# A change to a kernel

A Trainium2 kernel in Tile. Each change is traced through the code before it is run; then its result is given, and at the end why.

## The inputs

From the reference program:

~~~python
D_MODEL = 2048
BATCH = 1
SEQ = 512
DEPTH = 1
D_MIX = D_MODEL
D_FOURIER = D_MIX // 2
N_FOURIER_GROUPS = 4
FOURIER_GROUP = D_FOURIER // N_FOURIER_GROUPS
D_MLSTM = D_MIX - D_FOURIER
N_MLSTM_HEADS = 4
HEAD_V = D_MLSTM // N_MLSTM_HEADS
HEAD_QK = HEAD_V // 2
D_QK = N_MLSTM_HEADS * HEAD_QK
N_GATES = 4 * N_MLSTM_HEADS
D_IN = D_FOURIER + 2 * D_QK + 2 * D_MLSTM + N_GATES
CHUNK = 64
D_FF = 5632
CONV_W = 3
N_MOD = 6
EPS = 1e-6
M_INIT = -1e30
kernel_name = "hybrid_fnet_mlstm_convffn_adaln_block"
_drawn_inputs = setup_inputs
def setup_inputs(seed: int = 0) -> dict:
    key = jax.random.key(seed)
    ks = jax.random.split(key, 20)
    f32 = jnp.float32
    H = N_MLSTM_HEADS
    x = jax.random.normal(ks[0], (BATCH, SEQ, D_MODEL), f32)
    c = jax.random.normal(ks[1], (BATCH, D_MODEL), f32)
    w_ada = jax.random.normal(ks[2], (D_MODEL, N_MOD * D_MODEL), f32) * (0.5 * D_MODEL ** -0.5)
    b_ada = 0.02 * jax.random.normal(ks[3], (N_MOD * D_MODEL,), f32)
    norm1_w = 1.0 + 0.02 * jax.random.normal(ks[4], (D_MODEL,), f32)
    w_in = jax.random.normal(ks[5], (D_MODEL, D_IN), f32) * (D_MODEL ** -0.5)
    bi_f = -1.0 + 0.1 * jax.random.normal(ks[6], (H,), f32)
    bf_f = jnp.linspace(3.0, 6.0, H, dtype=f32) + 0.1 * jax.random.normal(ks[7], (H,), f32)
    bi_b = -1.0 + 0.1 * jax.random.normal(ks[8], (H,), f32)
    bf_b = jnp.linspace(3.0, 6.0, H, dtype=f32) + 0.1 * jax.random.normal(ks[9], (H,), f32)
    b_gates = jnp.concatenate([bi_f, bf_f, bi_b, bf_b])
    mlstm_norm_w = 1.0 + 0.02 * jax.random.normal(ks[10], (D_MLSTM,), f32)
    w_out = jax.random.normal(ks[11], (D_MIX, D_MODEL), f32) * (D_MIX ** -0.5)
    norm2_w = 1.0 + 0.02 * jax.random.normal(ks[12], (D_MODEL,), f32)
    w_up = jax.random.normal(ks[13], (D_MODEL, 2 * D_FF), f32) * (D_MODEL ** -0.5)
    w_conv = jax.random.normal(ks[14], (CONV_W, 2 * D_FF), f32) * (CONV_W ** -0.5)
    b_conv = 0.02 * jax.random.normal(ks[15], (2 * D_FF,), f32)
    w_down = jax.random.normal(ks[16], (D_FF, D_MODEL), f32) * (D_FF ** -0.5)
    norm_f_w = 1.0 + 0.02 * jax.random.normal(ks[17], (D_MODEL,), f32)
    return {"x": x, "c": c, "w_ada": w_ada, "b_ada": b_ada, "norm1_w": norm1_w,
            "w_in": w_in, "b_gates": b_gates, "mlstm_norm_w": mlstm_norm_w, "w_out": w_out,
            "norm2_w": norm2_w, "w_up": w_up, "w_conv": w_conv, "b_conv": b_conv,
            "w_down": w_down, "norm_f_w": norm_f_w}
def setup_inputs(seed=0):
    import zlib
    import numpy as np
    out = dict(_drawn_inputs(seed))
    spreads = {}
    factors = {'norm1_w': 8.0, 'mlstm_norm_w': 27.951, 'norm2_w': 8.0, 'b_conv': 8.0, 'norm_f_w': 8.182}
    for name, (base, spread) in spreads.items():
        noise = np.random.default_rng([zlib.crc32(name.encode()), seed]).standard_normal(out[name].shape)
        drawn = base * np.exp(spread * noise) if base else spread * noise
        out[name] = __import__('jax').numpy.asarray(drawn.astype(out[name].dtype))
    for name, factor in factors.items():
        out[name] = (out[name] * factor).astype(out[name].dtype)
    return out
~~~

## The kernel

This version passes the check below. Parts that the changes do not touch are left out, as marked.

~~~python
from contextlib import ExitStack
from functools import partial
import numpy as np
import concourse.bass as bass
import concourse.tile as tile
from concourse import mybir
from concourse._compat import with_exitstack
F32 = mybir.dt.float32
F32R = mybir.dt.float32r
I32 = mybir.dt.int32
AF = mybir.ActivationFunctionType
ALU = mybir.AluOpType
PSUM = bass.MemoryType.PSUM
P = 128
D = 2048
S = 512
KT = D // P
NH = 4
DK = 128
DV = 256
DFF = 5632
NF = DFF // P
EPS = 1e-6
NEG = -1e30
QSCALE = DK ** -0.5
KBLOCKS = [4, 4, 4, 4, 3]
NPLAIN = 6
# ... lines 28 to 33 stand in the diff
_o = 0
for _n, _w in (("bada", 96), ("n1", 16), ("n2", 16), ("nf", 16), ("bg", 1), ("mn", 8), ("c", 16)):
    VC[_n] = _o
    _o += _w
NVEC = _o
@with_exitstack
def block_kernel(ctx: ExitStack, tc: tile.TileContext, xT, vec, wada, wg, wqk, wv0, wvu,
                 wout, wup, wdown, cst, rmask, ftab, crow, cvec, outT):
    nc = tc.nc
    mm = nc.tensor.matmul
    const = ctx.enter_context(tc.tile_pool(name="const", bufs=1))
# ... lines 45 to 50 stand in the diff
    pX = px.enter_context(tc.tile_pool(name="pX", bufs=1, side="right"))
    mov = big.tile([P, 8 * 2048], F32R, name="mov")
    mov512 = mov.rearrange("p (i c) -> p i c", c=S)
    movt = mov.rearrange("p (t u h k c) -> p t u h k c", t=2, u=2, h=2, k=8)
    def T512(name, dt=F32):
        return tmp["p"].tile([P, S], dt, tag="t", name=name)
    vt = const.tile([P, NVEC], F32, name="vt")
    identr = const.tile([P, P], F32R, name="identr")
    ident = identr.bitcast(F32)
    def load_consts():
        nc.sync.dma_start(vt, vec)
        nc.scalar.activation(vcols("c", 0, KT), vcols("c", 0, KT), AF.Silu)
        ident0 = T512("ident0")
        nc.sync.dma_start(ident0[:, 0:P], cst[:, 0:P])
        nc.vector.tensor_copy(identr, ident0[:, 0:P])
    onesf = const.tile([P, P], F32, name="onesf")
    nc.vector.memset(onesf, 1.0)
# ... lines 68 to 72 left out
    S2 = const.tile([P, KT], F32, name="S2")
    A2 = const.tile([P, KT], F32, name="A2")
    G2 = const.tile([P, KT], F32, name="G2")
# ... lines 76 to 79 left out
    def raw_tile(src, w, name):
        r = wp.tile([P, 1024], F32, tag="raw", bufs=4, name=name)
        nc.sync.dma_start(r[:, :w], src)
        return r
    def split(src, w, name, into=None):
        if into is None:
            hi = wp.tile([P, 1024], F32R, tag="whi", name=name + "h")
            lo = wp.tile([P, 1024], F32R, tag="wlo", name=name + "l")
        else:
            hi, lo = into[:, 0:1024], into[:, 1024:2048]
        nc.scalar.activation(hi[:, :w], src, AF.Copy)
        nc.vector.tensor_tensor(lo[:, :w], src, hi[:, :w].bitcast(F32), op=ALU.subtract)
        return hi, lo
    def rsqrt_cols(dst, src, n, scale):
        v = tiny.tile([P, 8], F32, tag="rs_v", name="rs_v")
        y = tiny.tile([P, 8], F32, tag="rs_y", name="rs_y")
        z = tiny.tile([P, 8], F32, tag="rs_z", name="rs_z")
        v, y, z = v[:, :n], y[:, :n], z[:, :n]
        nc.vector.tensor_scalar(v, src, scale, EPS, op0=ALU.mult, op1=ALU.add)
        nc.vector.tensor_scalar(y.bitcast(I32), v.bitcast(I32), -0.5, float(0x5F3759DF), op0=ALU.mult, op1=ALU.add)
        for it in range(3):
            nc.vector.scalar_tensor_tensor(z, y, -0.5, y, op0=ALU.mult, op1=ALU.mult)
            nc.vector.tensor_tensor(z, z, v, op=ALU.mult)
            nc.vector.scalar_tensor_tensor(dst if it == 2 else y, z, 1.5, y, op0=ALU.add, op1=ALU.mult)
    def bcast_rows(ps, cols, put):
        dg = T512("dg")
        for j in range(cols.shape[1]):
            sl = slice(j * P, (j + 1) * P)
            nc.vector.tensor_scalar(dg[:, sl], ident, cols[:, j:j + 1], None, op0=ALU.mult)
            put(ps[:, sl], onesf, dg[:, sl], start=True, stop=True)
    ada = {"late": []}
    adaD = const.tile([P, 2, KT, 4], F32, name="adaD")
    def load_c(j):
        cr = T512("cr")
        nc.sync.dma_start(cr[0:1, :], crow[:, j * S:(j + 1) * S])
        return cr
    def silu_quarter(dst, ps, cr):
# ... lines 117 to 123 stand in the diff
            nc.vector.scalar_tensor_tensor(r, r, 1.0, sb, op0=ALU.mult, op1=ALU.mult, accum_out=part)
        else:
            ada["pool"] = nc.gpsimd.tensor_tensor(r, r, sb, op=ALU.mult)
            ada["late"].append((r, part))
            if w == S:
                ada_late(2)
    def ada_late(n):
        while len(ada["late"]) > n:
            r, part = ada["late"].pop(0)
            nc.scalar.activation(r, r, AF.Copy, accum_out=part)
    def ada_cols(dst, kind, mod, slot, k0, n, parts):
        ada_late(0)
        s = slice(k0, k0 + n)
        nc.vector.tensor_tensor(dst, adaD[:, slot, s, 0], adaD[:, slot, s, 1], op=ALU.add)
        for i in range(2, parts):
            nc.vector.tensor_tensor(dst, dst, adaD[:, slot, s, i], op=ALU.add)
        nc.vector.scalar_tensor_tensor(dst, dst, 0.0 if kind == "g" else 1.0, vcols("bada", mod * 16 + k0, n),
                                       op0=ALU.add, op1=ALU.add)
        if kind != "g":
            nc.vector.tensor_tensor(dst, dst, vcols(kind, k0, n), op=ALU.mult)
    bt = [None] * 16
    btl = [None] * 16
    def big_tiles(k):
        return mov512[:, k, :], mov512[:, KT + k, :]
    psm = ctx.enter_context(tc.tile_pool(name="psm", bufs=4, space=PSUM))
    pss = ctx.enter_context(tc.tile_pool(name="pss", bufs=4, space=PSUM))
    def side(name):
        return pss.tile([P, S], F32, tag="s", name=name)
    pa = ctx.enter_context(ExitStack())
    pst = pa.enter_context(ExitStack())
    pS = pst.enter_context(tc.tile_pool(name="pS", bufs=1))
    silb = pS.tile([P, D], F32, tag="silb", name="silb")
    ada.update(p=pS, n=8)
    o_t = [None] * 8
    def evac_o(ps, i):
        o_t[i] = pX.tile([P, S], F32, tag=f"x{8 + i}", name=f"o{i}")
        nc.scalar.activation(o_t[i], ps, AF.Copy)
    def evac_qk(ps, which, qk):
        hi, lo = qk[:, 2 * which, :], qk[:, 2 * which + 1, :]
        if which == 0:
            nc.scalar.activation(hi, ps, AF.Copy, scale=QSCALE)
            nc.vector.scalar_tensor_tensor(lo, ps, QSCALE, hi.bitcast(F32), op0=ALU.mult, op1=ALU.subtract)
        else:
            nc.scalar.activation(hi, ps, AF.Copy)
            nc.vector.tensor_tensor(lo, ps, hi.bitcast(F32), op=ALU.subtract)
    def evac_v(ps, t, v):
        nc.scalar.activation(v[:, 0, t, 0:DV], ps, AF.Copy)
        nc.vector.tensor_tensor(v[:, 1, t, 0:DV], ps, v[:, 0, t, 0:DV].bitcast(F32), op=ALU.subtract)
    def ones_cols(v):
        nc.vector.memset(v[:, 0, :, DV:258].bitcast(F32), 1.0)
        nc.vector.memset(v[:, 1, :, DV:258].bitcast(F32), 0.0)
    def kouter(pss_, wh, wl, k):
        for m, ps in enumerate(pss_):
            sl = slice(m * P, (m + 1) * P)
            mm(ps, wh[:, sl], bt[k], start=k == 0, stop=False)
            mm(ps, wh[:, sl], btl[k], start=False, stop=False)
            mm(ps, wl[:, sl], bt[k], start=False, stop=k == KT - 1)
# ... lines 181 to 187 stand in the diff
            for slot, (kind, m, dst) in enumerate(mods):
                for k in range(KT):
                    ada_unit(m, slot, k, u, S, sb, pool=shared)
                    if u == 3 and k == KT - 1:
                        ada_cols(dst, kind, m, slot, 0, KT, 4)
                    yield
    def pace(n):
        for _ in range(n):
            next(ada["g"], None)
    sideq = []
    def tick():
        while sideq:
            if next(sideq[0], None) is not None:
                return
            sideq.pop(0)
    def mtile(ps, src, korder, rh, rl, name, nk=KT):
        for _ in mtile_units(ps, src, korder, rh, rl, name, nk):
            pass
    def mtile_units(ps, src, korder, rh, rl, name, nk=KT, step=None):
        step = step or -(-nk // -(-nk // 8))
        for u0 in range(0, nk, step):
            n = min(step, nk - u0)
            r = raw_tile(src(u0, n), n * P, f"{name}_{u0}")
            wh, wl = split(r[:, :n * P], n * P, f"{name}_{u0}")
            for i in range(n):
                k = korder[u0 + i]
                sl = slice(i * P, (i + 1) * P)
                st, sp = u0 + i == 0, u0 + i == nk - 1
                mm(ps, wh[:, sl], rh[k], start=st, stop=False)
                mm(ps, wh[:, sl], rl[k], start=False, stop=False)
# ... lines 218 to 220 left out
            yield
    KORD = list(range(KT))
    def proj(i, name):
        ps = psm.tile([P, S], F32, tag="mm", name=name)
        mtile(ps, lambda u0, n: wqk[i, u0 // 8], KORD, bt, btl, name)
        pace(8)
# ... lines 227 to 230 left out
    def natural_unit(i, u, name):
        r = raw_tile(wvu[i, u], 1024, f"{name}_{u}")
        return split(r, 1024, f"{name}_{u}")
    def natural(i, name):
        bank = [psm.tile([P, S], F32, tag="mm", name=f"{name}{t}") for t in range(2)]
        acc = [bank[t // 2][:, t % 2 * DV:(t % 2 + 1) * DV] for t in range(4)]
        for u in range(4):
            wh, wl = natural_unit(i, u, name)
            if u == 0:
                for b in bank:
                    mm(b, zeros[:, 0:1].to_broadcast([P, P]), wh[:, 0:S], start=True, stop=False)
            for step, (t, k) in enumerate(token_order(4 * u, 4 * u + 4)):
                sw = slice((k - 4 * u) * DV, (k - 4 * u + 1) * DV)
                sl = slice(t * P, (t + 1) * P)
                mm(acc[t], bt[k][:, sl], wh[:, sw], start=False, stop=False)
                mm(acc[t], btl[k][:, sl], wh[:, sw], start=False, stop=False)
# ... lines 247 to 249 left out
            pace(4)
        return acc
    V0U = [0, 3, 6, 9, 12, 14, KT]
    def v0_unit(u):
        n = (V0U[u + 1] - V0U[u]) * 272
        r = raw_tile(wv0[:, V0U[u] * 272:V0U[u] * 272 + n], n, f"v0_{u}")
        return split(r[:, :n], n, f"v0_{u}")
    def natural_gates(first):
        acc = [psm.tile([P, S], F32, tag="mm", name=f"v0_{t}")[:, 0:272] for t in range(4)]
        for u in range(6):
            wh, wl = first[u] if u < len(first) else v0_unit(u)
            for t, k in token_order(V0U[u], V0U[u + 1]):
                sw = slice((k - V0U[u]) * 272, (k - V0U[u] + 1) * 272)
                sl = slice(t * P, (t + 1) * P)
                mm(acc[t], bt[k][:, sl], wh[:, sw], start=k == 0, stop=False)
                mm(acc[t], btl[k][:, sl], wh[:, sw], start=False, stop=False)
                mm(acc[t], bt[k][:, sl], wl[:, sw], start=False, stop=k == KT - 1)
            pace(3)
# ... lines 268 to 271 left out
    def load_x(k):
        x = (pS if 8 <= k < 13 else pX).tile([P, S], F32, tag=f"x{k}", name=f"x{k}")
        pinned(nc.sync.dma_start, x, xT[k])
        x_t.append(x)
    ssq1 = pS.tile([P, S], F32, tag="ssq", name="ssq1")
    def scale_tile(k):
# ... lines 278 to 294 left out
        else:
            sq = T512("sq")
# ... lines 297 to 306 left out
    g_ps = [side(f"g{i}") if i % 2 else psm.tile([P, S], F32, tag="mm", name=f"g{i}") for i in range(8)]
# ... lines 308 to 327 left out
    g_ps = [psm.tile([P, S], F32, tag="mm", name=f"h{i}") for i in range(4)] + [side("h4"), side("h5")]
# ... lines 329 to 337 left out
        raw = 0 < k < 13
# ... lines 339 to 360 left out
    bias = const.tile([P, 14], F32, name="bias")
# ... lines 362 to 387 left out
    pA = pa.enter_context(tc.tile_pool(name="pA", bufs=1))
    def G64(name):
        return pA.tile([P, 640], F32, tag="pb", bufs=8, name=name)[0:64, 0:S]
# ... lines 391 to 395 left out
        ada.update(p=pA, n=6)
        def unit(c, w, k, acc, first, pool):
            r = pA.tile([P, S], F32, tag="ar", bufs=ada["n"], name=f"wb{k}_{c}")[:, 0:w]
# ... lines 399 to 443 left out
    c2 = pA.tile([P, S], F32R, tag="c2", name="c2")
# ... lines 445 to 448 left out
        for dst, o in ((fr, 0), (ir, 64)):
# ... lines 450 to 452 left out
        nc.scalar.activation(e, e, AF.Exp, scale=-1.0)
# ... lines 454 to 478 left out
    def mlstm(h, qk, v, o):
        ph, pl = [], []
        for t in range(4):
# ... lines 482 to 486 left out
            hi = pA.tile([P, 640], F32R, tag="pb", bufs=8, name=f"ph{h}_{t}")
            lo = pA.tile([P, 640], F32R, tag="pb", bufs=8, name=f"pl{h}_{t}")
            ph.append(hi)
            pl.append(lo)
            for d in range(2):
                j0, j1 = (t * P, S) if d == 0 else (0, (t + 1) * P)
                w = j1 - j0
                dst = slice(0, w) if d == 0 else slice(640 - w, 640)
# ... lines 495 to 506 left out
        for j in range(4):
# ... lines 508 to 520 left out
            dn = tiny.tile([P, 2], F32, tag="dn", name="dn")
# ... lines 522 to 530 left out
            jk = tiny.tile([P, DV], F32, tag="jk", bufs=1, name="jk")
# ... lines 532 to 554 left out
    def gate_rows(acc):
# ... lines 556 to 563 left out
        rows = side("grows")
        mm(rows, grep, graw, start=True, stop=True)
# ... lines 566 to 576 left out
    for h in range(NH):
        qk_t = pA.tile([P, 4, S], F32R, tag="qk", name=f"qk{h}")
        v_t = pA.tile([P, 2, 4, 258], F32R, tag="v", name=f"v{h}")
        if h == 0:
            acc = natural_gates(v0_first)
            rows = gate_rows(acc)
# ... lines 583 to 603 left out
    def fourier_tables():
        th = pA.tile([P, 2048], F32R, tag="qk", name="th")
        tl = pA.tile([P, 2064], F32R, tag="v", name="tl")
        for o, w in ((0, 1024), (1024, 772)):
            r = raw_tile(ftab[:, o:o + w], w, f"ft{o}")
            nc.scalar.activation(th[:, o:o + w], r[:, :w], AF.Copy)
            nc.vector.tensor_tensor(tl[:, o:o + w], r[:, :w], th[:, o:o + w].bitcast(F32), op=ALU.subtract)
        ft.update(th=th, tl=tl)
        yield 1
    sideq.append(fourier_tables())
    def fourier(g, ufs):
        ub = []
        for t in range(2):
            uf = ufs[t]
            hi = pA.tile([P, 640], F32R, tag="pb", bufs=8, name="uh")
            lo = pA.tile([P, 640], F32R, tag="pb", bufs=8, name="ul")
            nc.scalar.activation(hi[:, :S], uf, AF.Copy)
            nc.vector.tensor_tensor(lo[:, :S], uf, hi[:, :S].bitcast(F32), op=ALU.subtract)
            ub.append((hi, lo))
        yield 1
        th, tl = ft["th"], ft["tl"]
        cs = []
        for dt in range(2):
            chi = pA.tile([P, 640], F32R, tag="pb", bufs=8, name="chi")
            clo = pA.tile([P, 640], F32R, tag="pb", bufs=8, name="clo")
            cv = [c[:, 0:516].rearrange("p (a k) -> p a k", a=2) for c in (chi, clo)]
            for c in cv:
                nc.vector.memset(c[:, :, 257:258].bitcast(F32), 0.0)
            for par, n in ((0, 129), (1, 128)):
                ps = side(f"F{g}_{dt}_{par}")
                sl = slice(par * DV + dt * P, par * DV + dt * P + P)
# ... lines 635 to 641 left out
                nc.scalar.activation(cv[0][:, :, par:257:2], pv, AF.Copy)
                nc.vector.tensor_tensor(cv[1][:, :, par:257:2], pv, cv[0][:, :, par:257:2].bitcast(F32), op=ALU.subtract)
            cs.append((chi, clo))
            yield 1
        out = []
        for n, (to, co) in enumerate(((256, 258), (0, 0), (128, 0))):
            ps = side(f"Y{g}_{n}")
# ... lines 649 to 654 left out
            out.append(ps)
        qs = T512("qs")
        nc.scalar.activation(qs[:, :258], out[0][:, :258], AF.Copy)
        for i, (f, b) in enumerate(((ALU.subtract, ALU.add), (ALU.add, ALU.subtract))):
# ... lines 659 to 662 left out
        yield 1
    for g in range(4):
        sideq.append(fourier(g, uf[g] or fold(g, natural(3 + g, f"un{g}"))))
    xa = [None] * 16
# ... lines 667 to 669 left out
    def mix_split(k):
        mh[k], ml[k] = (movt[:, :, k // 8, i, k % 8, :] for i in range(2))
        x = halves(mix[k])
        nc.scalar.activation(mh[k], x, AF.Copy)
        nc.vector.tensor_tensor(ml[k], x, mh[k].bitcast(F32), op=ALU.subtract)
    def load_xa(k):
        xa[k] = XA[k // 8][:, k % 8, :]
        nc.sync.dma_start(xa[k], xT[k])
    keep = ctx.enter_context(tc.tile_pool(name="keep", bufs=1, space=bass.MemoryType.DRAM))
    xkept = keep.tile([KT, P, S], F32, name="xkept")
    def wo_src(m):
        return lambda u0, n: wout[m, u0 // 8]
    def wo_tile(m):
        ps = psm.tile([P, S], F32, tag="mm", name=f"wo{m}")
        return ps, mtile_units(halves(ps), wo_src(m), KORD, mh, ml, f"wo{m}")
    while len(sideq) > 1:
        tick()
    for k in range(14):
        mix_split(k)
    first = [wo_tile(m) for m in range(4)]
    for _, g in first:
        next(g)
    while sideq:
        tick()
    mix_split(14)
    mix_split(15)
    px.close()
    px = ctx.enter_context(ExitStack())
    pX = px.enter_context(tc.tile_pool(name="pXA", bufs=1, side="right", reuse_waits="tile"))
    XA = [pX.tile([P, 8, S], F32, name=f"XA{u}") for u in range(2)]
    for k in range(3):
# ... lines 701 to 715 stand in the diff
            ps, g = wo_tile(m)
            for _ in g:
                pass
        if m + 3 < KT:
            load_xa(m + 3)
        pace(6)
        nc.vector.scalar_tensor_tensor(xa[m], ps, G1[:, m:m + 1], xa[m], op0=ALU.mult, op1=ALU.add)
# ... lines 723 to 743 stand in the diff
            wh, wl = ws[m][k // 8]
            sl = slice(k % 8 * P, (k % 8 + 1) * P)
# ... lines 746 to 834 stand in the diff
        wh, wl = w
        hi, lo = words[i]
        for k in range(nk):
            if k in steps:
                next(norm, None)
            sl = slice(off + k * P, off + (k + 1) * P)
            r = slice(at + k * 256, at + (k + 1) * 256)
            (partial(pinned, mm) if steps else mm)(ps, wh[:, sl], hi[:, r], start=start and k == 0, stop=False,
                                                   skip_group_check=not start)
            mm(ps, wh[:, sl], lo[:, r], start=False, stop=False, skip_group_check=not start)
            mm(ps, wl[:, sl], hi[:, r], start=False, stop=k == nk - 1, skip_group_check=not start)
    gkept = [keep.tile([2, 7, P, n * 256], F32, name=f"gkept{b}") for b, n in enumerate(KBLOCKS)]
    gplain = keep.tile([NPLAIN, 2, P, S], F32, name="gplain")
    kpairs = [(b, i) for b, n in enumerate(KBLOCKS) for i in range(n)]
    pr = ctx.enter_context(ExitStack())
# ... lines 850 to 858 stand in the diff
                nc.vector.tensor_tensor(dst, b, c[i0], op=ALU.add)
            else:
# ... lines 861 to 941 stand in the diff
    def part(b):
        return 1024 * (b % 2)
    def load_words(b):
        n = KBLOCKS[b] * 256
        for i in SEVEN:
            for h in range(2):
                nc.sync.dma_start(words[i][h][:, part(b):part(b) + n].bitcast(F32), gkept[b][h, i - 1])
    plain = [[slot(2 * i + h)[:, 1024:1024 + S] for i in range(NPLAIN)] for h in range(2)]
    def load_plain():
        for i in range(NPLAIN):
            for h in range(2):
                nc.sync.dma_start(plain[h][i].bitcast(F32), gplain[i, h])
    st = pR.tile([P, 8, 256], F32, tag="gst", name="spare")
    spare = [{i: st[:, 3 * j + n, :] for n, i in enumerate((1, 5, 6))} for j in range(2)]
    load_words(0)
    load_words(1)
    off = 0
    for b, nk in enumerate(KBLOCKS):
        w = 2 * nk * P
        for d in range(4):
            ws = weights([wdown[:, off + j * w:off + (j + 1) * w] for j in range(4)], w, f"dn{b}_{d}")
            off += 4 * w
            ps, c, rows = [{}, {}], [{}, {}], [None, None]
            for i, wt in zip(SEVEN, ws):
# ... lines 966 to 972 stand in the diff
                    product(a, i, wt, j * nk * P, nk, part(b), i in (1, 2, 5))
                    quarters(f"dn{b}_{m}", i, a, c[j], rows[j], nG2[:, m:m + 1], G2[:, m + 1:m + 2], spare[j])
            for j in range(2):
                for r in range(2):
                    nc.gpsimd.dma_start(xkept[4 * d + 2 * j + r], rows[j][r], accum_op=ALU.add)
        if b + 2 < len(KBLOCKS):
            load_words(b + 2)
        elif b + 2 == len(KBLOCKS):
            load_plain()
    pr.close()
    pz = ctx.enter_context(tc.tile_pool(name="pz", bufs=1, side="right", reuse_waits="tile"))
    xz = pz.tile([P, KT, S], F32, name="xz")
# ... lines 985 to 991 stand in the diff
        nc.scalar.activation(sq, x, AF.Square)
        if 0 < m < KT - 1:
            nc.gpsimd.tensor_tensor(ssq[:, t], ssq[:, t], sq, op=ALU.add)
        if m % 3 == 2:
            nc.scalar.activation(x, x, AF.Copy, scale=vcol("nf", m))
        return sqt
    def down(m, t=slice(0, S)):
        ps = psm.tile([P, S], F32, tag="mm", name=f"dz_{m}_{t.start}")[:, t]
        base = off + m * NPLAIN * P
        mtile(ps, lambda u0, n: wdown[:, base + u0 * P:base + (u0 + n) * P], list(range(NPLAIN)),
              [g[:, t] for g in plain[0]], [g[:, t] for g in plain[1]], f"dz_{m}_{t.start}", nk=NPLAIN)
        return ps
    for m in range(NWHOLE):
        ps = down(m)
        nc.vector.scalar_tensor_tensor(xa[m], ps, G2[:, m:m + 1], xa[m], op0=ALU.mult, op1=ALU.add)
        add_ssq(m, slice(0, S))
    for it, t in enumerate(TAIL):
        n = t.stop - t.start
        for m in range(NWHOLE, KT):
            ps = down(m, t)
            x = xa[m][:, t]
            nc.vector.scalar_tensor_tensor(x, ps, G2[:, m:m + 1], x, op0=ALU.mult, op1=ALU.add)
            sqt = add_ssq(m, t)
        rps = row_rstd(rstd_cols([ssq, sqt], t))
        rb = T512("rb")[:, t]
        nc.scalar.activation(rb, rps, AF.Copy)
        per = S // n
        for m in range(KT):
            if m % per == 0:
                y = T512("y")
            yt = y[:, m % per * n:(m % per + 1) * n]
            if m % 3 == 2:
                nc.gpsimd.tensor_tensor(yt, xa[m][:, t], rb, op=ALU.mult)
            else:
                nc.vector.scalar_tensor_tensor(yt, xa[m][:, t], vcol("nf", m), rps, op0=ALU.mult, op1=ALU.mult)
            if m % per == per - 1:
                eng = nc.sync if m // per % 2 == 0 or it == 0 else nc.scalar
                eng.dma_start(outT[m + 1 - per:m + 1, :, t].rearrange("m p t -> p m t"),
                              y.rearrange("p (m t) -> p m t", m=per) if per > 1 else y[:, None, 0:n])
def _tables():
    n = np.arange(256, dtype=np.float64)
    ke, ko = np.arange(0, 257, 2), np.arange(1, 256, 2)
    def ang(a, b, mod):
        r = np.outer(a, b) % mod
        return 2 * np.pi * r / mod
# ... lines 1037 to 1063 left out
def _pack(inp):
    f = lambda n: np.asarray(inp[n])
    C = np.ascontiguousarray
# ... lines 1067 to 1073 left out
    cvec = C(np.stack([cols(wc[0]), cols(wc[1]), cols(wc[2]), cols(f("b_conv"))], 1))
# ... lines 1075 to 1078 left out
    qk = lambda h: [t(q0 + h * P), t(k0 + h * P)]
    wg = C(wi[:, np.concatenate([t(o0, 1024)] + qk(0) + qk(1) + qk(2))]).reshape(KT, P, 1792)
    wqk = C(wi[:, np.concatenate(qk(3))].reshape(2, 8, P, 2, P).transpose(3, 0, 2, 1, 4)).reshape(2, 2, P, 1024)
# ... lines 1082 to 1087 left out
    rows = np.concatenate([t(1024, 1024)] + fr)
    wout = C(f("w_out")[rows].reshape(2, 8, P, KT, P).transpose(3, 0, 2, 1, 4)).reshape(KT, 2, P, 1024)
    wup = C(f("w_up").reshape(2, 8, P, 2 * NF, P).transpose(3, 0, 2, 1, 4)).reshape(2 * NF, 2, P, 1024)
# ... lines 1091 to 1102 left out
def kernel(**inputs):
# ... lines 1104 to 1109 left out
    outT = nc.dram_tensor("outT", (KT, P, S), F32, kind="ExternalOutput").ap()
# ... lines 1111 to 1113 left out
    got = np.asarray(r.results[0]["outT"])
    return np.ascontiguousarray(got.reshape(D, S).T)[None]
~~~

## The check

Each version is built for the chip and then run in the instruction-level simulator with its race detector on. The run must end, and the outputs must be finite and agree with the reference within bounds. A version can fail by a data race, a semaphore race, a deadlock, NaN or inf, wrong values, a read of memory that it has not written, or a refusal by the build. The simulator fills memory that was never written with NaN and refuses most reads of bytes that still belong to an earlier tile. Tile gives a tile its slot at its first write; tiles of one tag take their slots in the order in which the code first writes them, while other ready work may be reordered; a deadlock over slots is found when the kernel is built.

## Change 1, to the kernel above

~~~diff
--- before.py
+++ after.py
@@ -28,6 +28,7 @@
 FPLAIN = 2 * sum(KBLOCKS)
 SEVEN = (1, 2, 6, 5, 7, 3, 4)
 NWHOLE = 6
+EARLY = 3
 TAIL = [slice(0, 256), slice(256, 512)]
 HALVES = [slice(0, 256), slice(256, 512)]
 VC = {}
@@ -45,6 +46,7 @@
     big = ctx.enter_context(tc.tile_pool(name="big", bufs=1))
     wp = ctx.enter_context(tc.tile_pool(name="wp", bufs=3))
     tiny = ctx.enter_context(tc.tile_pool(name="tiny", bufs=4))
+    sbp = ctx.enter_context(tc.tile_pool(name="sbp", bufs=1))
     tmps = ctx.enter_context(ExitStack())
     tmp = {"p": tmps.enter_context(tc.tile_pool(name="tmp", bufs=6))}
     px = ctx.enter_context(ExitStack())
@@ -117,7 +119,10 @@
         mm(ps, onesf[0:1, :], cr[0:1, :], start=True, stop=True)
         nc.scalar.activation(dst, ps, AF.Silu)
     def ada_unit(mod, slot, k, u, w, sb, pool=None):
-        r = ada["p"].tile([P, w], F32, tag="ar", bufs=ada["n"], name=f"ad{mod}_{k}_{u}")
+        if "ring" in ada:
+            r = ada["ring"][k % 4]
+        else:
+            r = ada["p"].tile([P, w], F32, tag="ar", bufs=ada["n"], name=f"ad{mod}_{k}_{u}")
         nc.sync.dma_start(r, wada[mod, k, :, u * w:(u + 1) * w])
         part = adaD[:, slot, k, u:u + 1]
         if not ((k if w == S else u) % 2 if pool is None else pool):
@@ -181,7 +186,7 @@
     def ada_gen(mods, pool, n, shared=None):
         ada.update(p=pool, n=n)
         for u in range(4):
-            sb = pool.tile([P, S], F32, tag="sb", name=f"silu{u}")
+            sb = sbp.tile([P, S], F32, tag="sb", name=f"silu{u}")
             cq = side(f"cq{u}")
             bcast_rows(cq, vcols("c", 4 * u, 4), mm)
             nc.vector.tensor_copy(sb, cq)
@@ -701,15 +706,24 @@
         load_xa(k)
     for _, g in first:
         next(g, None)
-    def add_square(ssq, m, pool=False):
+    ada_late(0)
+    pa.close()
+    pC = ctx.enter_context(tc.tile_pool(name="pC", bufs=1, reuse_waits="tile"))
+    mov2 = pC.tile([P, 5 * 2048], F32R, name="mov2")
+    ring = pC.tile([P, 2048], F32, tag="m13", name="ring")
+    ada["ring"] = [ring[:, i * S:(i + 1) * S] for i in range(4)]
+    def slot(i):
+        return mov[:, i * 2048:(i + 1) * 2048] if i < 8 else mov2[:, (i - 8) * 2048:(i - 7) * 2048]
+    def add_square(ssq, m):
         sq = T512("sq")
         nc.scalar.activation(sq, xa[m], AF.Square)
         if ssq is None:
             return sq
         nc.vector.tensor_tensor(ssq, ssq, sq, op=ALU.add)
         return ssq
+    LAST = (13, 14, 15)
     ssq = None
-    for m in range(KT - 2):
+    for m in range(LAST[0]):
         if m < 4:
             ps = first[m][0]
         else:
@@ -723,21 +737,69 @@
         nc.sync.dma_start(xkept[m], xa[m])
         ssq = add_square(ssq, m)
     pace(4 * 64)
-    def held(i, name):
-        return pA.tile([P, 2048 + 16 * i], F32R, tag=("qk", "v")[i], name=name)
+    del ada["ring"]
     ws = {}
-    for m, into in ((14, held), (15, lambda i, name: None)):
-        ws[m] = [split(raw_tile(wout[m, u], 1024, f"wo{m}_{u}"), 1024, f"wo{m}_{u}", into(u, f"wh{m}_{u}"))
-                 for u in range(2)]
+    for m, into in zip(LAST, ((8, 9), (10, 11), (12, None))):
+        ws[m] = [split(raw_tile(wout[m, u], 1024, f"wo{m}_{u}"), 1024, f"wo{m}_{u}",
+                       into[u] and slot(into[u])) for u in range(2)]
+    cvt = pC.tile([P, 4, 2 * NF], F32, tag="cvt", name="cvt")
+    nc.sync.dma_start(cvt, cvec)
+    nc.vector.tensor_scalar(cvt[:, 0:3, 0:NF], cvt[:, 0:3, 0:NF], -1.0, None, op0=ALU.mult)
     sq = T512("sq")
     rb = T512("rb")
+    words = {1: (0, 1), 2: (2, 3), 3: (6, 7), 4: (4, 5), 5: (8, 9), 6: (10, 11)}
+    words = {i: tuple(slot(j) for j in w) for i, w in words.items()}
     def norm_half(t):
         rc = rstd_cols([ssq, sq], t, partial(pinned, mm))
         yield
         nc.vector.tensor_copy(rb[:, t], row_rstd(rc, partial(pinned, mm)))
         yield
+    def xblock(u, it):
+        return XA[u][:, :, HALVES[it]]
+    def blk(a):
+        return a.rearrange("p (k c) -> p k c", c=256)
+    GROUPS = [slice(0, 4), slice(4, 8)]
+    def words_of(i, b, sign, g):
+        hi, lo = (blk(w)[:, g] for w in words[i])
+        nc.scalar.activation(hi, b[:, g], AF.Copy, scale=sign)
+        nc.vector.scalar_tensor_tensor(lo, b[:, g], sign, hi.bitcast(F32), op0=ALU.mult, op1=ALU.subtract)
+    def norm2_group(u, it, g):
+        b = xblock(u, it)
+        nc.vector.tensor_tensor(b[:, g], b[:, g], rb[:, None, HALVES[it]].to_broadcast([P, 4, 256]), op=ALU.mult)
+        for k in range(8 * u + g.start, 8 * u + g.stop):
+            x = xa[k][:, HALVES[it]]
+            nc.scalar.activation(x, x, AF.Identity, scale=A2[:, k:k + 1], bias=S2[:, k:k + 1])
+    (b11, b12), (b21, b22) = ([xblock(u, it) for it in range(2)] for u in range(2))
+    def minus(dst, a, b, g):
+        nc.vector.tensor_tensor(dst[:, g], a[:, g], b[:, g], op=ALU.subtract)
+    def first_half():
+        for u, b in enumerate((b11, b21)):
+            for g in GROUPS:
+                norm2_group(u, 0, g)
+                words_of(1 + u, b, -1.0, g)
+    def second_half():
+        for g in GROUPS:
+            norm2_group(0, 1, g)
+            minus(b11, b12, b11, g)
+            words_of(5, b11, 1.0, g)
+        yield
+        for g in GROUPS:
+            norm2_group(1, 1, g)
+            minus(b12, b22, b12, g)
+            words_of(3, b22, -1.0, g)
+            minus(b22, b22, b11, g)
+            words_of(6, b22, 1.0, g)
+        yield
+        words[7] = (slot(12), pC.tile([P, 2048], F32R, tag="m13", name="m13"))
+        for g in GROUPS:
+            words_of(7, b12, -1.0, g)
+        for g in GROUPS:
+            minus(b21, b21, b22, g)
+            words_of(4, b21, 1.0, g)
+        yield
     norm = iter(())
-    for it, m in ((0, 14), (0, 15), (1, 15), (1, 14)):
+    half0 = None
+    for n, (it, m) in enumerate([(0, m) for m in LAST] + [(1, m) for m in reversed(LAST)]):
         t = HALVES[it]
         ps = psm.tile([P, S], F32, tag="mm", name=f"wo{m}_{it}")[:, t]
         for k in range(KT):
@@ -746,89 +808,64 @@
             pinned(mm, ps, wh[:, sl], mh[k][:, it], start=k == 0, stop=False)
             mm(ps, wh[:, sl], ml[k][:, it], start=False, stop=False)
             mm(ps, wl[:, sl], mh[k][:, it], start=False, stop=k == KT - 1)
-            if it and (m, k) in ((15, 5), (14, 1)):
-                next(norm, None)
+            if n == 3 and k in (4, 14):
+                next(norm)
+                if k == 14:
+                    first_half()
         x = xa[m][:, t]
         xc = T512("xc")[:, t]
         nc.vector.scalar_tensor_tensor(xc, ps, G1[:, m:m + 1], x, op0=ALU.mult, op1=ALU.add)
         nc.scalar.activation(x, xc, AF.Copy)
         nc.sync.dma_start(xkept[m, :, t], xc)
-        q = sq[:, t]
-        nc.scalar.activation(q, xc, AF.Square)
-        if (it, m) in ((0, 14), (1, 15)):
+        if n % 3 == 2:
+            nc.scalar.activation(sq[:, t], xc, AF.Square)
+            norm = norm_half(t)
+        else:
+            q = T512("sqa")[:, t]
+            nc.scalar.activation(q, xc, AF.Square)
             nc.vector.tensor_tensor(ssq[:, t], ssq[:, t], q, op=ALU.add)
-        if (it, m) == (0, 15):
-            norm = norm_half(t)
-    norm = norm_half(HALVES[1])
-    pa.close()
-    pC = ctx.enter_context(tc.tile_pool(name="pC", bufs=1, reuse_waits="tile"))
-    mov2 = pC.tile([P, 6 * 2048], F32R, name="mov2")
-    cvt = pC.tile([P, 4, 2 * NF], F32, tag="cvt", name="cvt")
-    nc.sync.dma_start(cvt, cvec)
-    nc.vector.tensor_scalar(cvt[:, 0:3, 0:NF], cvt[:, 0:3, 0:NF], -1.0, None, op0=ALU.mult)
-    def slot(i):
-        return mov[:, i * 2048:(i + 1) * 2048] if i < 8 else mov2[:, (i - 8) * 2048:(i - 7) * 2048]
-    words = {1: (0, 1), 2: (2, 3), 3: (6, 7), 4: (4, 5), 5: (8, 9), 6: (10, 11), 7: (12, 13)}
-    words = {i: tuple(slot(j) for j in w) for i, w in words.items()}
-    def xblock(u, it):
-        return XA[u][:, :, HALVES[it]]
-    def blk(a):
-        return a.rearrange("p (k c) -> p k c", c=256)
-    def words_of(i, b, sign):
-        hi, lo = (blk(w) for w in words[i])
-        nc.scalar.activation(hi, b, AF.Copy, scale=sign)
-        nc.vector.scalar_tensor_tensor(lo, b, sign, hi.bitcast(F32), op0=ALU.mult, op1=ALU.subtract)
-    def norm2_block(u, it):
-        b = xblock(u, it)
-        nc.vector.tensor_tensor(b, b, rb[:, None, HALVES[it]].to_broadcast([P, 8, 256]), op=ALU.mult)
-        for k in range(8 * u, 8 * u + 8):
-            x = xa[k][:, HALVES[it]]
-            nc.scalar.activation(x, x, AF.Identity, scale=A2[:, k:k + 1], bias=S2[:, k:k + 1])
-        return b
-    def second_half():
-        b12 = norm2_block(0, 1)
-        nc.vector.tensor_tensor(b11, b12, b11, op=ALU.subtract)
-        words_of(5, b11, 1.0)
-        b22 = norm2_block(1, 1)
-        words_of(3, b22, -1.0)
-        nc.vector.tensor_tensor(b12, b12, b22, op=ALU.subtract)
-        nc.vector.tensor_tensor(b22, b22, b11, op=ALU.subtract)
-        words_of(6, b22, 1.0)
-        words_of(7, b12, 1.0)
-        nc.vector.tensor_tensor(b21, b21, b22, op=ALU.subtract)
-        words_of(4, b21, 1.0)
-    b11 = norm2_block(0, 0)
-    words_of(1, b11, -1.0)
-    b21 = norm2_block(1, 0)
-    words_of(2, b21, -1.0)
-    nbank = [0]
-    def bank(name):
-        nbank[0] += 1
-        pool, tag = ((psm, "mm"), (pss, "s"))[nbank[0] % 2]
+    def bank(name, long=False):
+        pool, tag = (psm, "mm") if long else (pss, "s")
         return pool.tile([P, S], F32, tag=tag, name=name)[:, 0:256]
     rawp = {"p": None, "n": 0}
     def raw1024(name):
         rawp["n"] += 1
         if rawp["p"] is not None and rawp["n"] % 2:
-            return rawp["p"].tile([P, 1024], F32, tag="raw2", bufs=4, name=name)
+            return rawp["p"].tile([P, 1024], F32, tag="raw2", bufs=3, name=name)
         return wp.tile([P, 1024], F32, tag="raw", bufs=4, name=name)
+    def load(w, name, of, *more):
+        r = raw1024(name)[:, :w]
+        nc.sync.dma_start(r, of)
+        for o in more:
+            nc.gpsimd.dma_start(r, o, accum_op=ALU.add)
+        return r
+    def add(dst, a, b):
+        nc.vector.tensor_tensor(dst, a, b, op=ALU.add)
     def weights(srcs, w, name):
-        s11, s12, s21, s22 = srcs
-        def load(what, of):
-            r = raw1024(f"{name}{what}")[:, :w]
-            nc.sync.dma_start(r, of)
-            return r
-        a11, a12, a21, a22 = load("a", s11), load("b", s12), load("g", s21), load("d", s22)
+        a11, a12, a21, a22 = (load(w, f"{name}{c}", a) for c, a in zip("abgd", srcs))
         yield split(a11, w, f"{name}1")
         yield split(a12, w, f"{name}2")
         q5 = raw1024(f"{name}e")[:, :w]
-        nc.vector.tensor_tensor(q5, a21, a22, op=ALU.add)
-        nc.vector.tensor_tensor(a21, a21, a11, op=ALU.add)
-        nc.vector.tensor_tensor(a11, a11, q5, op=ALU.add)
+        add(q5, a21, a22)
+        add(a21, a21, a11)
+        add(a11, a11, q5)
         yield split(a11, w, f"{name}6")
         yield split(q5, w, f"{name}5")
         yield split(a21, w, f"{name}7")
-        nc.vector.tensor_tensor(a12, a12, a11, op=ALU.add)
+        add(a12, a12, a11)
+        yield split(a12, w, f"{name}3")
+        yield split(a22, w, f"{name}4")
+    def weights_early(srcs, w, name):
+        s11, s12, s21, s22 = srcs
+        yield split(load(w, f"{name}a", s11), w, f"{name}1")
+        yield split(load(w, f"{name}b", s12), w, f"{name}2")
+        yield split(load(w, f"{name}e", s21, s22), w, f"{name}5")
+        q7, a22, a12 = load(w, f"{name}g", s21, s11), load(w, f"{name}d", s22), load(w, f"{name}c", s12)
+        q6 = raw1024(f"{name}f")[:, :w]
+        add(q6, q7, a22)
+        yield split(q6, w, f"{name}6")
+        yield split(q7, w, f"{name}7")
+        add(a12, a12, q6)
         yield split(a12, w, f"{name}3")
         yield split(a22, w, f"{name}4")
     def product(ps, i, w, off, nk, at, start, steps=()):
@@ -850,9 +887,14 @@
     BANK = {1: "a", 2: "b", 6: "a", 5: "c", 7: "a", 3: "c", 4: "a"}
     def cv(i, ch):
         return cvt[:, i, ch:ch + 1]
-    def quarters(name, i, b, c, rows, g1=1.0, g2=1.0, spare=None):
+    def quarters(name, i, b, c, rows, g1=1.0, g2=1.0, spare=None, early=False):
         def copy(scale):
-            c[i] = spare[i] if spare else pC.tile([P, 256], F32, tag=f"c{i}", name=f"{name}c{i}")
+            if spare:
+                c[i] = spare[i]
+            elif i == 1:
+                c[i] = tiny.tile([P, 256], F32, tag="jk", bufs=1, name=f"{name}c1")
+            else:
+                c[i] = pR.tile([P, 256], F32, tag=f"c{i}", bufs=EARLY if i == 5 else 1, name=f"{name}c{i}")
             nc.scalar.activation(c[i], b, AF.Copy, scale=scale)
         def both(dst, i0, g):
             if isinstance(g, float):
@@ -861,81 +903,128 @@
                 nc.vector.scalar_tensor_tensor(dst, b, g, c[i0], op0=ALU.mult, op1=ALU.add)
         if i == 1 or i == 6:
             copy(g1)
+            if i == 6 and early:
+                nc.vector.tensor_tensor(c[6], c[6], c[5], op=ALU.add)
         elif i == 5:
             copy(g2)
+        elif i == 2 and early:
+            c[2] = pC.tile([P, 256], F32, tag="c2", bufs=EARLY, name=f"{name}c2")
+            both(c[2], 1, g1)
         elif i == 2:
             both(rows[0][:, 0:256], 1, g1)
         elif i == 7:
             both(rows[1][:, 256:S], 5, g2)
         elif i == 3:
             both(rows[0][:, 256:S], 6, g1)
+            if early:
+                nc.scalar.activation(rows[0][:, 0:256], c[2], AF.Copy)
         else:
             nc.scalar.activation(rows[1][:, 0:256], b, AF.Copy, scale=g2)
-    def up_tiles(f):
-        ws = weights([wup[ch, u] for ch in (f, NF + f) for u in range(2)], 1024, f"up{f}")
-        got, ps, c, rows = {}, {}, {}, None
-        for i in SEVEN if f else (1, 2, 5, 6, 7, 3, 4):
-            while i not in got:
-                got[SEVEN[len(got)]] = next(ws)
-            if BANK[i] not in ps:
-                ps[BANK[i]] = bank(f"up{f}{BANK[i]}")
-            if i == 2:
-                rows = [T512("cr") for _ in range(2)]
-            b = ps[BANK[i]]
-            product(b, i, got[i], 0, 8, 0, i in (1, 2, 5), {(0, 1): (4,), (0, 2): (4,)}.get((f, i), ()))
-            quarters(f"up{f}", i, b, c, rows)
+    class UpTile:
+        def __init__(self, f):
+            early = f < EARLY
+            self.f, self.name, self.early = f, f"up{f}", early
+            self.order = (1, 2, 5, 6, 7, 3, 4) if early else SEVEN
+            self.ws = (weights_early if early else weights)([wup[ch, u] for ch in (f, NF + f) for u in range(2)],
+                                                            1024, self.name)
+            self.got, self.ps, self.c, self.rows = {}, {}, {}, [None, None]
+        def words(self):
+            i = self.order[len(self.got)]
+            self.got[i] = next(self.ws)
+        def product(self, i, steps=()):
+            if BANK[i] not in self.ps or self.early and i == 3:
+                self.ps[BANK[i]] = bank(f"{self.name}{BANK[i]}{i}", i == 1)
+                start = True
+            else:
+                start = False
+            if i in (3 if self.early else 2, 7):
+                self.rows[i // 7] = T512("cr")
+            b = self.ps[BANK[i]]
+            product(b, i, self.got[i], 0, 8, 0, start, steps)
+            quarters(self.name, i, b, self.c, self.rows, early=self.early)
+        def post(self):
+            f, us = self.f, []
+            for half in range(2):
+                ch, r = half * NF + f, self.rows[half]
+                u = T512("u")
+                nc.scalar.activation(u, r, AF.Identity, bias=cv(3, ch), scale=cv(1, ch))
+                yield
+                nc.vector.scalar_tensor_tensor(u[:, 1:S], r[:, 0:S - 1], cv(0, ch), u[:, 1:S], op0=ALU.mult, op1=ALU.add)
+                nc.vector.scalar_tensor_tensor(u[:, 0:S - 1], r[:, 1:S], cv(2, ch), u[:, 0:S - 1], op0=ALU.mult,
+                                               op1=ALU.add)
+                us.append(u)
+                if half == 0:
+                    nc.scalar.activation(u, u, AF.Silu)
             yield
-        us = []
-        for half in range(2):
-            ch, r = half * NF + f, rows[half]
-            u = T512("u")
-            nc.scalar.activation(u, r, AF.Identity, bias=cv(3, ch), scale=cv(1, ch))
-            nc.vector.scalar_tensor_tensor(u[:, 1:S], r[:, 0:S - 1], cv(0, ch), u[:, 1:S], op0=ALU.mult, op1=ALU.add)
-            nc.vector.scalar_tensor_tensor(u[:, 0:S - 1], r[:, 1:S], cv(2, ch), u[:, 0:S - 1], op0=ALU.mult, op1=ALU.add)
-            us.append(u)
-        nc.scalar.activation(us[0], us[0], AF.Silu)
-        gate(f, *us)
-        yield
+            yield from gate(f, *us)
     gst = [None]
     def gate(f, a, v):
         if f >= FPLAIN:
             nc.vector.tensor_tensor(v, a, v, op=ALU.mult)
-            for i, w in enumerate(split(v, S, f"g{f}")):
-                nc.sync.dma_start(gplain[f - FPLAIN, i], w[:, :S].bitcast(F32))
+            hi = pR.tile([P, 1024], F32R, tag="gh", name=f"gh{f}")[:, 0:S]
+            nc.scalar.activation(hi, v, AF.Copy)
+            lo = v.bitcast(F32R)
+            nc.vector.tensor_tensor(lo, v, hi.bitcast(F32), op=ALU.subtract)
+            for i, w in enumerate((hi, lo)):
+                nc.sync.dma_start(gplain[f - FPLAIN, i], w.bitcast(F32))
             return
         if f % 2 == 0:
             gst[0] = pR.tile([P, 8, 256], F32, tag="gst", name=f"gst{f}")
         st = gst[0]
         nc.vector.scalar_tensor_tensor(st[:, 1:3, :] if f % 2 else st[:, 0:8:7, :], halves(a), -1.0, halves(v),
                                        op0=ALU.mult, op1=ALU.mult)
+        yield
         if f % 2 == 0:
             return
         n11, n21, n22, s4, s5, s6, s7, n12 = (st[:, i, :] for i in range(8))
         nc.vector.tensor_tensor(s5, n11, n12, op=ALU.subtract)
         nc.vector.tensor_tensor(s7, n22, n12, op=ALU.subtract)
+        yield
         nc.vector.scalar_tensor_tensor(s6, s5, -1.0, n22, op0=ALU.mult, op1=ALU.subtract)
         nc.vector.scalar_tensor_tensor(s4, n21, -1.0, s6, op0=ALU.mult, op1=ALU.subtract)
+        yield
         b, i = kpairs[f // 2]
         for j0, j1 in ((0, 4), (4, 7)):
-            n = (j1 - j0) * 256
-            for h, w in enumerate(split(st[:, j0:j1, :].rearrange("p i c -> p (i c)"), n, f"g{f}_{j0}")):
-                nc.sync.dma_start(gkept[b][h, j0:j1, :, i * 256:(i + 1) * 256].rearrange("i p c -> p i c"),
-                                  w[:, :n].bitcast(F32).rearrange("p (i c) -> p i c", c=256))
-    g = up_tiles(0)
-    next(g)
-    next(g)
-    second_half()
-    px.close()
-    pR = pr.enter_context(tc.tile_pool(name="pR", bufs=1, side="right", reuse_waits="tile"))
-    rawp["p"] = pR
-    for _ in g:
-        pass
-    ada["g"] = ada_gen([("g", 5, G2)], pR, 2, False)
-    for f in range(1, NF):
-        for _ in up_tiles(f):
+            hi = pR.tile([P, 1024], F32R, tag="gh", name=f"gh{f}_{j0}").rearrange("p (i c) -> p i c", c=256)[:, :j1 - j0, :]
+            part = st[:, j0:j1, :]
+            nc.scalar.activation(hi, part, AF.Copy)
+            yield
+            lo = part.bitcast(F32R)
+            nc.vector.tensor_tensor(lo, part, hi.bitcast(F32), op=ALU.subtract)
+            for h, w in enumerate((hi, lo)):
+                nc.gpsimd.dma_start(gkept[b][h, j0:j1, :, i * 256:(i + 1) * 256].rearrange("i p c -> p i c"),
+                                    w.bitcast(F32))
+            yield
+    tiles = [UpTile(f) for f in range(NF)]
+    steps = [(tiles[f], i) for f in range(EARLY) for i in (1, 2)] + [(tiles[f], 5) for f in range(EARLY)]
+    steps += [(tiles[f], i) for f in range(EARLY) for i in (6, 7, 3, 4)]
+    steps += [(t, i) for t in tiles[EARLY:] for i in t.order]
+    posts = []
+    seam = second_half()
+    AHEAD = 2
+    ahead = 0
+    for n, (t, i) in enumerate(steps):
+        while ahead < min(n + 1 + AHEAD, len(steps)):
+            steps[ahead][0].words()
+            ahead += 1
+        t.product(i, {0: (4,), 1: (6,)}.get(n, ()))
+        if n in (1, 3, 5):
+            next(seam)
+            if n == 5:
+                px.close()
+                pR = pr.enter_context(tc.tile_pool(name="pR", bufs=1, side="right", reuse_waits="tile"))
+                rawp["p"] = pR
+                ada["g"] = ada_gen([("g", 5, G2)], pR, 2, False)
+        for _ in range(2 if n < 40 else 1):
+            if posts and next(posts[0], "end") == "end":
+                posts.pop(0)
+        if i == 4:
+            posts.append(t.post())
+            if t.f >= 8:
+                pace(2)
+    for g in posts:
+        for _ in g:
             pass
-        if f > 1:
-            pace(2)
     pace(64)
     nG2 = const.tile([P, KT], F32, name="nG2")
     nc.vector.tensor_scalar(nG2, G2, -1.0, None, op0=ALU.mult)
@@ -966,7 +1055,7 @@
                 for j in range(2):
                     m = 4 * d + 2 * j
                     if BANK[i] not in ps[j]:
-                        ps[j][BANK[i]] = bank(f"dn{b}_{m}{BANK[i]}")
+                        ps[j][BANK[i]] = bank(f"dn{b}_{m}{BANK[i]}", i == 1)
                     if i == 2:
                         rows[j] = [T512("cr") for _ in range(2)]
                     a = ps[j][BANK[i]]
@@ -985,7 +1074,7 @@
     for m in range(KT):
         xa[m] = xz[:, m, :]
         nc.sync.dma_start(xa[m], xkept[m])
-    ssq = pC.tile([P, S], F32, tag="ssqf", name="ssqf")
+    ssq = pC.tile([P, 2048], F32, tag="m13", name="ssqf")[:, 0:S]
     def add_ssq(m, t):
         sqt = T512("sq") if m else ssq
         sq, x = sqt[:, t], xa[m][:, t]
~~~

### Trace

1. The diff in order.
 - `EARLY = 3`, plus a pool `sbp`, bufs 1.
 - `ada_unit` takes `r = ada["ring"][k % 4]` when a ring exists. `ada_gen` takes `sb` from `sbp`.
 - After the first `wo` tiles: `ada_late(0)`, `pa.close()`, then `pC` with `mov2` (slots 8 to 12), `ring` (tag `m13`, four [P, 512] pieces) and `slot`.
 - The output loop stops at m = 12. LAST = (13, 14, 15), with weights in slots 8 to 12 plus one `whi`/`wlo` pair.
 - norm2 and the words are made in groups: `first_half` inside the last output products, `second_half` as a three-step seam.
 - `bank` sends long banks to `psm` and short ones to `pss`. `raw2` has 3 bufs. `weights_early` uses accumulating DMAs.
 - `quarters` gets an early form. `UpTile`, `post` and `gate` become interleaved generators; `gh` and in-place low words replace `split`.
 - The down part names long banks; `ssqf` moves to tag `m13`.

2. Slots of `mov`. Does `first_half` overwrite `mh`/`ml` still being read? `movt` is laid out `(t u h k c)`, so token half 0 is elements 0 to 8191, slots 0 to 3, and half 1 is slots 4 to 7. `first_half` runs at n = 3, k = 14, when `it` is 1, and writes words 1 and 2, slots 0 to 3. The half-0 products were n = 0 to 2. Words 3 and 4 (slots 4 to 7) and 5 and 6 (slots 8 to 11) are written from step 1 of the up loop on, after all six output products. This closes.

3. Norm sums. n = 0 and 1 add to `ssq[:, 0:256]`, and n = 2 fills `sq` and makes `norm_half`. At n = 3, `next(norm)` at k = 4 and 14 gives `rb` half 0 before `first_half()`. For half 1, n = 3 and 4 add and n = 5 fills `sq`; the two `next(norm, None)` calls fall in up steps 0 (k = 4) and 1 (k = 6), before `next(seam)` at n = 1. Order and coverage agree.

4. Signs. b11 becomes b12 − b11 and feeds word 5. b12 becomes b22 − b12 and is written with −1.0, so word 7 is b12 − b22 as before. Word 3 reads b22 before `minus(b22, b22, b11, g)`. Word 4 uses b21 − b22. On the weight side, q7 = s21 + s11, q6 = q7 + s22, and word 3 is s12 + q6, the old sums. In an early tile, product 3 starts a new bank and `c[6]` has had `c[5]` added, so row 0's second half is P1 + P6 + P5 + P3. The algebra holds.

5. Ring counts. Words: `ahead < n + 3` holds at most 3 `whi` and 3 `wlo`, equal to `wp`'s bufs 3, and step n − 1's product precedes the third request. Raw: `weights` holds five, alternating between 4 `raw` and 3 `raw2`, at most 3 in each. An early tile from step 9 holds four, two in each pool. Posts: an even tile needs 4 calls and an odd one 10, against 14 steps per pair. At the middle of the loop the `t` tag holds at most two `cr` of the next tile, one or two old `cr` and two `u`, 5 or so of 6. `psm` holds three early `a` banks. `pR` exists after n = 5, before `c5` is needed at n = 6. No cycle is visible.

6. In-place low words. `lo = part.bitcast(F32R)` overwrites the values after `hi` is copied; the DMA reads follow. `gst` has one buffer, and the posts run in order, so the next even write waits. The accumulating DMAs are issued from gpsimd, where the Trainium skill's DMA page puts accumulate.

7. The modulation ring. Formerly each unit had its own tile, so a deferred reader kept its tile alive. Now `r` is a fixed piece, reused every 4 values of k. Who reads it late? The gpsimd branch appends `(r, part)` and calls `ada_late(2)`, which pops only while more than two are waiting. The DMA into `r` comes at the head of the unit, before the append.

8. By hand with `shared=None`, the default: the branch test is `k % 2` for w = S, so odd k are deferred.
 - k = 1: DMA and multiply in `ring[1]`; late = [1].
 - k = 3: `ring[3]`; late = [1, 3].
 - k = 5: `5 % 4` is 1, so `nc.sync.dma_start(r, ...)` overwrites `ring[1]`, and the multiply puts k = 5's product there. Then late = [1, 3, 5], and `ada_late(2)` pops k = 1, whose `activation(r, r, AF.Copy, accum_out=part)` sums k = 5's product into `adaD[:, slot, 1, u]`.
 - k = 7: the same, and k = 3 gets k = 7's sum.
 - A boundary: 13 and 15 are pending, and the next run's k = 1 overwrites `ring[1]` before 13 is summed.
 Tile orders these accesses as traced, so nothing races and nothing is unwritten; the sums are simply another row block's. The `ada_late(0)` in `ada_cols` saves only the last two.

9. Does `shared` reach this generator as None? The call that made the live generator is in the omitted lines. With True, three waiting entries would span k to k + 2 and the four pieces would be enough; with False nothing is deferred. The printed lines bear on it: only the `ada_gen` call in `pR` passes `False`, and the default is `shared=None`. The test `(k if w == S else u) % 2 if pool is None` has an arm for w = S with no pool, and `ada_gen` is the printed caller that passes w = S. That arm serves the default call, so alternating k is the likely case.

10. Is the ring in use at all? `pace(6)` per m and `pace(4 * 64)` still follow its creation, and `del ada["ring"]` comes after them. The generator is evidently unfinished when `pa` closes, which is why `sb` moved to `sbp`. The affected columns feed norm2's A2 or S2; errors of the size of whole dot products there reach every up product.

11. Reuse of `m13`. The word tile `m13` follows `ring`, whose last accesses precede `del ada["ring"]`, with late entries flushed by `ada_cols`. `ssqf` follows `pr.close()` and the plain loads, after the last word-7 product. This closes. Space totals cannot be formed from the printed lines.

12. Weighing. Words, signs, norm halves, banks and generator order hold. The deferred sums over a four-piece ring are met first: with alternating units a piece is refilled before its pending sum is taken. The remaining doubt is the hidden call's argument. The forecast is finite but wrong modulation columns, hence wrong values in the output.

Verdict before the run: it gives wrong values (chance of passing: 27 in 100).

### Result

The version deadlocked.

~~~text
DeadlockException: Deadlock detected!
Tile ad5_2_1_11655 (needed by I-11656, InstDMACopy from kernel.py::126) is waiting for a slot of tag 'ar' of pool 'pR' (bufs=2); all of that tag's slots are held by ad5_0_1_11411, ad5_1_1_11414.
Tile u_10836 (needed by I-10837, InstActivation from kernel.py::950) is waiting for a slot of tag 't' of pool 'tmp' (bufs=6); all of that tag's slots are held by cr_10319, cr_10466, cr_10563, cr_10710, cr_10807, u_10801.
Tile up16c1_11191 (needed by I-11192, InstActivation from kernel.py::898) is waiting for a slot of tag 'jk' of pool 'tiny' (bufs=1); all of that tag's slots are held by up15c1_10947.
Tile up17e_11417 (needed by I-11418, InstTensorTensor from kernel.py::843) is waiting for a slot of tag 'raw' of pool 'wp' (bufs=4); all of that tag's slots are held by up16b_11084, up16d_11088, up17a_11326, up17g_11330.
Tile up163h_11262 (needed by I-11264, InstActivation from kernel.py::92) is waiting for a slot of tag 'whi' of pool 'wp' (bufs=3); all of that tag's slots are held by up154h_11051, up166h_11162, up167h_11229.
Tile up18g_11590 (needed by I-11591, InstDMACopy from kernel.py::838) is waiting for a slot of tag 'raw2' of pool 'pR' (bufs=3); all of that tag's slots are held by up17b_11328, up17d_11332, up18a_11586.
If the tiles on a line above must be live at the same time, raise bufs= for their tag or give some of them another tag.
  line 1200, in kernel: with tile.TileContext(nc, schedule_with_timeline_sim=True) as tc:
~~~

## Trying a fix

The first blocked tile is `u_10836`: tag `t` has 6 slots, held by five `cr` and `u_10801`. The change's `post` has a bare `yield` between its `half` loop and `yield from gate(f, *us)`. An even post therefore takes 5 calls and an odd one 11, 16 per pair, against 14 steps from n = 40. From post 5 at n = 42 the delay grows, and post 12 starts only at n = 101. By n = 102 the slots hold tile 12's second row, both rows of tiles 13 and 14, and the first `u`. Only the second `u` frees tile 12's row. The `jk`, `whi`, `raw`, `raw2` and `ar` lines follow. A repair must bring the calls down to 14 per pair. Removing that one pause does so without more slots or bunched calls.

~~~diff
--- before.py
+++ after.py
@@ -956,5 +956,4 @@
                 if half == 0:
                     nc.scalar.activation(u, u, AF.Silu)
-            yield
             yield from gate(f, *us)
     gst = [None]
~~~

Even posts now take 4 calls and odd ones 10, so post 12 runs at n = 94 to 97 and post 13 at 98 to 107. At most five `t` tiles are then live, and six are there. No space is added and `gst` keeps its order. The main risk is a fault hidden by the deadlock: `ring` refilled before a deferred sum, which depends on an unprinted call, or something in the down part that was never reached. Chance of passing: 72 in 100.

The patched version gave wrong values.

~~~text
output 0 (1, 512, 2048): relative error 3.022e-01 (under 2e-2 is asked for); farthest at (0, 499, 1596): 21.23590087890625 for -11.456128120422363
~~~

### A second try, on top of the first

The first fault is gone: the version builds and ends. A fault that the deadlock hid now shows, a relative error of 3.022e-01 against 2e-2. Steps 7 and 8 name it. With alternating units, `ada_late(2)` leaves k = 1 and k = 3 waiting while k = 5 takes `ring[5 % 4]`. Its `nc.sync.dma_start(r, ...)` refills the piece, and the sum then written for k = 1 is that of k = 5. Tile orders this, so only values suffer. The unprinted call likely leaves `shared` at None; these columns likely reach `A2` or `S2`. A repair must sum a waiting piece before its refill. Calling `ada_late(1)` on taking a piece leaves at most the newest entry waiting, one or two units old, while the piece's former user is four units old. Outside the ring the queue keeps its depth.

~~~diff
--- before.py
+++ after.py
@@ -121,4 +121,5 @@
     def ada_unit(mod, slot, k, u, w, sb, pool=None):
         if "ring" in ada:
+            ada_late(1)
             r = ada["ring"][k % 4]
         else:
~~~

Units come with k counting 0 to 15, so a piece returns after exactly four units, across runs too. Its former entry is then summed before the new load, whether every unit or every second one is deferred. No tile or byte is added. What remains is the chance that the wrong values have another source in the up or down part; words, signs, weight sums, early rows and in-place low words were recounted and agree. Chance of passing: 87 in 100.

The patched version passed the check.

The run confirms both patches together in the simulator; the patched version was not run on a chip. They cure both faults. Given up are a pause before `gate` and some depth of the queue of deferred sums while the ring is in use. The first try's "must bring the calls down" is too strong: more calls per step could also clear the queue. The second try guessed the unprinted `shared`; its wrong values ending with that patch bears alternating units out, while which columns they reach stays unprinted.

## Why change 1 failed

The message gives the first rule: a tile waits until its tag has a free slot, so a queue's age counts against `bufs`. Before the change `up_tiles` finished its own post before the next tile began.

The second rule comes from the code: a fixed piece may be refilled only after its pending sum. Before the change each unit had its own `ar` tile, held until that sum.

On a chip. The build stops while the instructions are being ordered, so no program exists and nothing reaches a chip.

The trace in hindsight. Step 5 went wrong: "an even tile needs 4 calls and an odd one 10, against 14 steps per pair". It left out one call per tile: either the unchanged context line `yield` in `post` or the call that ends the generator; the figures 4 and 10 fit both. The true counts were 5 and 11. A balance of 14 against 14 does suffice, as the patched version shows, but "5 or so of 6" for tag `t` rested on it. Running `posts` from n = 40 to n = 102 would have shown that a seventh tile was needed. Step 5's "No cycle is visible" did not hold.

Steps 7, 8 and 12 named the modulation ring, and the second run bears them out: once the build ended, the values were wrong, and they came right when at most one sum was left pending as a piece was taken. The forecast of wrong values was thus a real fault, met only after the deadlock that step 5 missed.

To carry over. When a change drains per-tile generators from a FIFO, count every yield, unchanged context lines included, plus the ending call, against the calls per trip. If supply falls short, run the backlog forward to the end of the loop and see whether the tiles it keeps live exceed the tag's bufs. Where fixed pieces replace tiles, also check that each deferred reader runs before its piece is refilled.
